# Rotary embedding kernel: all DMA traffic moved to one ordered sync queue, with pair-sized stores and loads and a simplified cast schedule

A Trainium2 kernel in Tile, reviewed for correctness before it was run.

## The reference

~~~python
import numpy as np
def setup_inputs():
    batch, seq, dim = 16, 512, 1024
    num_heads = 16
    return {
        "x": np.random.randn(batch, seq, dim).astype(np.float32),
        "cos": np.random.randn(seq, dim // num_heads // 2).astype(np.float32),
        "sin": np.random.randn(seq, dim // num_heads // 2).astype(np.float32),
        "num_heads": num_heads,
    }
def reference(x: np.ndarray, cos: np.ndarray, sin: np.ndarray, num_heads: int) -> np.ndarray:
    batch, seq, dim = x.shape
    head_dim = dim // num_heads
    half_dim = head_dim // 2
    x = x.reshape(batch, seq, num_heads, head_dim)
    x1, x2 = x[..., :half_dim], x[..., half_dim:]
    cos = cos[None, :, None, :]
    sin = sin[None, :, None, :]
    rotated = np.concatenate([
        x1 * cos - x2 * sin,
        x1 * sin + x2 * cos
    ], axis=-1)
    return rotated.astype(np.float32)
import numpy as _np_drawn
_drawn = setup_inputs
def setup_inputs():
    _np_drawn.random.seed(119921227)
    return _drawn()
~~~

## The kernel before

This version passed the check below.

~~~python
import dataclasses
from contextlib import ExitStack
import concourse.bass as bass
import concourse.tile as tile
from concourse import bass_utils, masks, mybir
from concourse._compat import with_exitstack
@with_exitstack
def kernel_body(
    ctx: ExitStack,
    tc: tile.TileContext,
    x: bass.AP,
    cos: bass.AP,
    sin: bass.AP,
    num_heads: int,
    out: bass.AP,
):
    nc = tc.nc
    P = nc.NUM_PARTITIONS
    batch, seq, dim = x.shape
    nh = num_heads
    hd = dim // nh
    half = hd // 2
    bf16 = mybir.dt.bfloat16
    f32 = mybir.dt.float32
    nb = 2
    nslabs = batch // nb
    rpp = nb * seq // P
    W = rpp * dim
    TP = seq // rpp
    TW = rpp * half
    out_flat = out.rearrange("b s h d -> b s (h d)")
    singles = ctx.enter_context(tc.tile_pool(name="singles", bufs=1))
    pairs = ctx.enter_context(tc.tile_pool(name="pairs", bufs=3))
    psum = ctx.enter_context(tc.tile_pool(
        name="psum", bufs=1, space=bass.MemoryType.PSUM))
    def view(t, offset, *dims):
        return dataclasses.replace(t, offset=t.offset + offset,
                                   ap=[t.ap[0], *[list(d) for d in dims]])
    places = [pairs.tile([P, 2 * W], f32, tag="pair", name="pair") for _ in range(3)]
    def here(s, n=1):
        return view(places[s // 2 % 3], s % 2 * W, (1, n * W))
    def there(t, s, n=1):
        return bass.AP(tensor=t.tensor, offset=t.offset + s // 2 * 2 * P * W + s % 2 * W,
                       ap=[[2 * W, P], [1, n * W]])
    def load(s, n=1):
        nc.sync.dma_start(out=here(s, n), in_=there(x, s, n))
    def store(s, n=1):
        nc.scalar.dma_start(out=there(out_flat, s, n), in_=here(s, n))
    load(0)
    cos_sb = singles.tile([TP, TW], f32, tag="cos_sb")
    sin_sb = singles.tile([TP, TW], f32, tag="sin_sb")
    for t, src in ((cos_sb, cos), (sin_sb, sin)):
        nc.scalar.dma_start(out=t, in_=bass.AP(
            tensor=src.tensor, offset=src.offset, ap=[[TW, TP], [1, TW]]))
    load(1)
    for p in range(2):
        nc.sync.dma_start(out=here(2, 2)[p::2], in_=there(x, 2, 2)[p::2])
    load(4, 2)
    pick = singles.tile([TP, 4 * P], bf16, tag="pick")
    nc.gpsimd.memset(pick, 0.0)
    for h in range(2):
        for g in range(2):
            part = view(pick, (2 * h + g) * P, (TP // 2, 2 * P // TP), (1, TP // 2))
            nc.gpsimd.affine_select(
                out=part, in_=part, compare_op=mybir.AluOpType.not_equal,
                fill=1.0 - 2.0 * g, base=-h, pattern=[[0, 2 * P // TP], [-2, TP // 2]],
                channel_multiplier=1)
    tab1 = singles.tile([TP, 2 * TW], bf16, tag="tab1")
    for i, t in enumerate((cos_sb, sin_sb)):
        nc.gpsimd.tensor_copy(out=view(tab1, i * TW, (1, TW)), in_=t)
    accs, tabs = [], []
    for h in range(2):
        acc = psum.tile([P, 2 * rpp * hd], f32, tag=f"acc{h}", name="acc")
        for i in range(2):
            for f in range(2):
                nc.tensor.matmul(
                    view(acc, i * rpp * hd + f * half, (hd, rpp), (1, half)),
                    view(pick, (2 * h + i * f) * P, (1, P)),
                    view(tab1, i * TW, (half, rpp), (1, half)),
                    start=True, stop=True)
        accs.append(acc)
        tabs.append(singles.tile([P, 2 * rpp * hd], bf16, tag=f"tab{h}", name="tab"))
    nc.vector.tensor_copy(out=tabs[0], in_=accs[0])
    passes = []
    for s in range(nslabs):
        r = 0
        for n in {0: (4, 4), nslabs - 1: (4, 2, 2)}.get(s, (rpp,)):
            passes.append((s, r, n))
            r += n
    def halves(u):
        s, r, n = u
        t = here(s).bitcast(bf16)
        return [view(t, (2 * r + i * n) * dim, (1, n * dim)) for i in range(2)]
    def cast(u):
        s, r, n = u
        copy(halves(u)[0], view(here(s), r * dim, (1, n * dim)))
    def copy(out, in_):
        tc.keep_in_program_order(nc.scalar.copy(out=out, in_=in_))
    ahead = list(passes)
    for _ in range(2):
        cast(ahead.pop(0))
    copy(tabs[1], accs[1])
    cast(ahead.pop(0))
    for i, u in enumerate(passes):
        s, r, n = u
        while ahead and len(passes) - len(ahead) < (i + 2 if s < nslabs - 2 else len(passes)):
            cast(ahead.pop(0))
        lo, up = halves(u)
        for t, a in ((up, 0), (lo, rpp * hd)):
            nc.vector.tensor_mul(
                out=t, in0=lo,
                in1=view(tabs[s % 2], a + r * hd, (hd, n), (0, nh), (1, hd)))
        nc.vector.tensor_add(
            out=up, in0=up, in1=view(lo, half, (hd, n * nh), (-half, 2), (1, half)))
        copy(view(here(s), r * dim, (1, n * dim)), up)
        if r + n == rpp:
            if s == 5:
                for p in range(2):
                    nc.scalar.dma_start(out=there(out_flat, 4, 2)[p::2], in_=here(4, 2)[p::2])
            elif s == 7:
                store(6, 2)
            elif s < 4:
                store(s)
            if s < 2:
                load(s + 6)
_INS = ['x', 'cos', 'sin', 'num_heads']
_OUTS = [((16, 512, 16, 64), 'float32')]
_NUMBERS = {'num_heads': 16}
def kernel(**inputs):
    import numpy as _np
    import concourse.bacc as _bacc
    import concourse.tile as _tile
    from concourse import mybir as _mybir
    from concourse.bass_utils import run_bass_kernel_spmd as _run
    nc = _bacc.Bacc("TRN2", target_bir_lowering=False, num_devices=1)
    arrays, args = {}, []
    for name in _INS:
        if name in _NUMBERS:
            args.append(_NUMBERS[name])
            continue
        a = _np.ascontiguousarray(inputs[name])
        if a.dtype.kind in "iu":
            a = a.astype(_np.int64)
        arrays[f"in_{name}_dram"] = a
        args.append(nc.dram_tensor(f"in_{name}_dram", a.shape, _mybir.dt.from_np(a.dtype), kind="ExternalInput").ap())
    for i, (shape, dtype) in enumerate(_OUTS):
        dt = _mybir.dt.from_np(_np.dtype(dtype))
        args.append(nc.dram_tensor(f"out_{i}_dram", shape, dt, kind="ExternalOutput").ap())
    with _tile.TileContext(nc) as tc:
        kernel_body(tc, *args)
    r = _run(nc, [arrays], core_ids=[0])
    got = tuple(r.results[0][f"out_{i}_dram"] for i in range(len(_OUTS)))
    return got[0]
~~~

## The change

Every DMA now goes out through one helper, `issue`, on the sync queue in program order, so the Scalar engine's queue carries only casts and copies. Stores move whole slab pairs of 64 KiB per partition. The first pair's store and the reload of its buffer are split into even and odd partitions, so that the reload of one half can start while the other half is still being stored. The lookahead list of casts is replaced by a direct rule: while slab s is computed, slab s+1 is cast.

~~~diff
--- before.py
+++ after.py
@@ -41,21 +41,23 @@
         return view(places[s // 2 % 3], s % 2 * W, (1, n * W))
     def there(t, s, n=1):
         return bass.AP(tensor=t.tensor, offset=t.offset + s // 2 * 2 * P * W + s % 2 * W,
                        ap=[[2 * W, P], [1, n * W]])
-    def load(s, n=1):
-        nc.sync.dma_start(out=here(s, n), in_=there(x, s, n))
-    def store(s, n=1):
-        nc.scalar.dma_start(out=there(out_flat, s, n), in_=here(s, n))
+    def issue(out, in_):
+        tc.keep_in_program_order(nc.sync.dma_start(out=out, in_=in_))
+    def load(s, n=1, parts=slice(None)):
+        issue(here(s, n)[parts], there(x, s, n)[parts])
+    def store(s, n=1, parts=slice(None)):
+        issue(there(out_flat, s, n)[parts], here(s, n)[parts])
+    EVEN, ODD = slice(0, P, 2), slice(1, P, 2)
     load(0)
     cos_sb = singles.tile([TP, TW], f32, tag="cos_sb")
     sin_sb = singles.tile([TP, TW], f32, tag="sin_sb")
     for t, src in ((cos_sb, cos), (sin_sb, sin)):
-        nc.scalar.dma_start(out=t, in_=bass.AP(
+        issue(t, bass.AP(
             tensor=src.tensor, offset=src.offset, ap=[[TW, TP], [1, TW]]))
     load(1)
-    for p in range(2):
-        nc.sync.dma_start(out=here(2, 2)[p::2], in_=there(x, 2, 2)[p::2])
+    load(2, 2)
     load(4, 2)
     pick = singles.tile([TP, 4 * P], bf16, tag="pick")
     nc.gpsimd.memset(pick, 0.0)
     for h in range(2):
@@ -95,35 +97,33 @@
         s, r, n = u
         copy(halves(u)[0], view(here(s), r * dim, (1, n * dim)))
     def copy(out, in_):
         tc.keep_in_program_order(nc.scalar.copy(out=out, in_=in_))
-    ahead = list(passes)
-    for _ in range(2):
-        cast(ahead.pop(0))
-    copy(tabs[1], accs[1])
-    cast(ahead.pop(0))
     for i, u in enumerate(passes):
         s, r, n = u
-        while ahead and len(passes) - len(ahead) < (i + 2 if s < nslabs - 2 else len(passes)):
-            cast(ahead.pop(0))
+        if i == 0:
+            cast(u)
+            cast(passes[1])
+            copy(tabs[1], accs[1])
+            cast(passes[2])
+        elif s > 0:
+            for v in passes:
+                if v[0] == s + 1:
+                    cast(v)
         lo, up = halves(u)
         for t, a in ((up, 0), (lo, rpp * hd)):
             nc.vector.tensor_mul(
                 out=t, in0=lo,
                 in1=view(tabs[s % 2], a + r * hd, (hd, n), (0, nh), (1, hd)))
         nc.vector.tensor_add(
             out=up, in0=up, in1=view(lo, half, (hd, n * nh), (-half, 2), (1, half)))
         copy(view(here(s), r * dim, (1, n * dim)), up)
-        if r + n == rpp:
-            if s == 5:
-                for p in range(2):
-                    nc.scalar.dma_start(out=there(out_flat, 4, 2)[p::2], in_=here(4, 2)[p::2])
-            elif s == 7:
-                store(6, 2)
-            elif s < 4:
-                store(s)
-            if s < 2:
-                load(s + 6)
+        if s == 1:
+            for act in (store, load):
+                for parts in (EVEN, ODD):
+                    act(0 if act is store else 6, 2, parts)
+        elif s % 2 and r + n == rpp:
+            store(s - 1, 2)
 _INS = ['x', 'cos', 'sin', 'num_heads']
 _OUTS = [((16, 512, 16, 64), 'float32')]
 _NUMBERS = {'num_heads': 16}
 def kernel(**inputs):
~~~

## The check

The check is the build for the chip, then a run in the instruction-level simulator with its race detector on. The run must end, and the outputs must be finite and agree with the reference within bounds. The ways it can end:

A. it passes
B. a data race: two accesses to the same memory (SBUF, PSUM or DRAM) that nothing orders, a PSUM bank conflict among them
C. a semaphore race: a wait that different increments can meet, or an increment or clear that is not ordered with a wait and can change what the wait sees
D. deadlock or hang: instructions wait on each other for ever, whether the build finds the cycle, the simulator stops, or the run times out
E. NaN or inf turns up in an output or on the way
F. wrong values: finite, but they differ from the reference by more than the check allows
G. a read of memory that was never written or still holds another tile's data, or an access out of bounds
H. the build refuses the kernel: no space, an operand or instruction that the hardware rules do not allow, or a check of the builder such as low-precision accumulation
I. the chip stops the program with an error

## The review, before the run

Sizes first: `rpp` = 8, `W` = 8192, `TP` = 64, `TW` = 256. Three pair tiles take 3 × 64 KiB = 192 KiB per partition and the singles about 8 KiB. That is about 200 KiB, under the roughly 208 KiB usable according to the Trainium skill's "SBUF — State Buffer". The two accumulators hold two PSUM banks each, on separate tags. The change touches none of this.

**Reuse of `places[0]` (highest risk).** Slabs 0 and 1 live there, and so do slabs 6 and 7. At `if s == 1` the order is store(0,2,EVEN), store(0,2,ODD), load(6,2,EVEN), load(6,2,ODD).
- Slab 1 has the single pass (1,0,8), so the block runs once. It comes after `copy(view(here(s), r * dim, (1, n * dim)), up)` for slab 1 and for both passes of slab 0.
- Each store reads bytes written by all three Scalar copies, so it waits for them.
- Each load overwrites what the store of the same parity reads. By the skill's "DMA: Bandwidth & Descriptors", being on one queue would not order the two data movements, but they use the same tile, so a completion wait is generated.
- EVEN load against ODD store touches disjoint partitions. If overlap tracking is coarser than that, the result is only an extra wait.
- The previous version already used `[p::2]` for a split load and a split store, and it passed the race detector. A split load over a split store of the same tile is new and deserves the least trust.

**Deadlock.** The sync queue now holds load 0, cos, sin, load 1, load 2-3, load 4-5, two stores, two loads, then stores of pairs 2, 4 and 6.
- The first blocking entry is store(0,2,EVEN). It needs slabs 0 and 1 finished, and those need loads 0 and 1, the tables and, because the cast of slab 2 is ahead of slab 1's output copy on the Scalar queue, load 2-3, all ahead of it.
- load(6) waits for stores directly ahead of it. store(2,2) sits behind load(6), but slabs 2 to 5 were loaded earlier and need nothing behind it.
- On the Scalar queue, slab 6 is cast at s = 5. It needs load(6), hence the output copies of slabs 0 and 1, which come earlier in that queue.
- Program order is a valid order for both queues, so there is no cycle. The three tiles of tag `pair` have three slots and never rotate.

**DMA semaphores.** There are 13 DMAs, six of them in flight at the start. With eight hardware lanes taken in turn, the ninth (load 6 EVEN) shares a lane with load 0. The tenth to thirteenth share with cos, sin, load 1 and load 2-3. Each earlier partner was consumed before the later DMA can issue, by way of casts, tables and stores. No wait can be met by the wrong increment.

**Casts.** There are 11 passes.
- i = 0 casts passes 0 and 1 (slab 0) and pass 2 (slab 1), with `copy(tabs[1], accs[1])` between, as before.
- i = 1 has s = 0 and casts nothing.
- s = 1 to 5 each cast the next slab's single pass. s = 6 casts slab 7's three passes. s = 7 finds no slab 8.
- Each pass is cast exactly once, before its `tensor_mul`. This matches the old Scalar order.

**Coverage.** Loads cover slabs 0, 1, 2-3, 4-5 and 6-7. Stores cover 0-1 as even and odd, then `store(s - 1, 2)` at s = 3, 5 and 7. At s = 7 the test `r + n == rpp` is true only for the last pass (6 + 2). No slab is missing or stored early.

**Indices.** `slice(0, P, 2)` and `slice(1, P, 2)` give 64 partitions each, the same as `p::2`. `slice(None)` is the identity on both sides. `here(6, 2)` maps to place 0 and `there` to pair 3. Rows of 64 KiB were already moved by `load(4, 2)` and `store(6, 2)`.

**Numerics.** The bf16 in-place layout, the tables and the Vector operations are unchanged.

**Builder.** `keep_in_program_order` was used only on Scalar copies and now takes DMA instructions. Its order agrees with the data dependencies. Rejecting a DMA, or weakening a data wait, would be a surprise in the builder.

Chances: A 87%, B 4%, C 2%, D 2%, E 0.5%, F 1%, G 1%, H 2%, I 0.5%.

Forecast: A.

## The result

The version passed the check. It also gave the right result on a Trainium2 chip.

## Which parts matter

Each of these was run through the same check:

- the change without its part at lines 53 to 57 (from `nc.scalar.dma_start(out=t, in_=bass.AP(`) of the kernel before: passed the check
- the change without its part at lines 116 to 125 (from `if r + n == rpp:`) of the kernel before: passed the check

## Why

The result is a pass, so the question is what keeps each risky place right.

**Reuse of `places[0]`.** Slabs 0 and 1 live in this tile, and `here(6, 2)` resolves to it again because 6 // 2 % 3 is 0. Three things must happen in turn:
- The Scalar copies write the f32 results of slabs 0 and 1.
- `store` reads them.
- `load` overwrites them.

The code traces them in that order. `copy(view(here(s), r * dim, (1, n * dim)), up)` stands above `if s == 1:`, and `for act in (store, load):` puts both stores before both loads. Dependencies are tracked over tile accesses, so each store waits for the copies and each load waits for the store of the same partitions. With (load, store) instead, the stores would have sent out slab 6 and 7 input as the results of slabs 0 and 1, which is wrong values (not run).

Being on one queue is not relied on for this work. The Trainium skill, in "DMA: Bandwidth & Descriptors", says that on one engine's queue a later completion shows that an earlier DMA has finished reading but not writing, that nothing orders DMAs across the 16 engines, and that only the full completion count means that all data has landed. `issue` therefore fixes issue order, while the tracked dependency supplies the wait.

**The block `if s == 1:` has no test of `r + n == rpp`.** It is safe because `{0: (4, 4), nslabs - 1: (4, 2, 2)}.get(s, (rpp,))` gives slab 1 one pass of 8 rows. Had slab 1 been split as slab 0 is, the block would have run after its first pass. It would have stored an unfinished half and then loaded slabs 6 and 7 over it (not run).

**Casts against the reload.** Slab 6 is cast in the trip with s = 5, because of `if v[0] == s + 1`. That is traced after the load of slabs 6 and 7 at s = 1, so the cast waits for that load. A cast traced before the load would have converted old bytes of the tile (not run). Counting all 11 passes, the new rule emits the casts and the copy of `tabs[1]` in the order the lookahead list gave.

**Two ordered queues.** On the sync queue, after the opening loads, the stores of slabs 0 and 1 come first, the load of slabs 6 and 7 next, and the stores of pairs 2, 4 and 6 last. On the Scalar queue, the output copies of slabs 0 and 1 come before the cast of slab 6.
- The cast waits for the load, the load for the stores, and the stores for the earlier copies.
- Every wait points backwards in code order, so there is no cycle.
- The three `pair` tiles have three slots, so no `pair` slot has to be released.

**Coverage.** `store(0, 2, parts)` runs for EVEN and ODD, and `store(s - 1, 2)` runs at s = 3, 5 and 7. At s = 7 it follows the last of three passes, by `r + n == rpp`. Both sides of a DMA take the same `parts`.

**The partial runs.** Two more runs passed: one without the part at lines 53 to 57 (table loads and the load of slabs 2 and 3), and one without the part at lines 116 to 125 (stores and reload). So neither part is needed to make the other pass, and no hidden dependence between them showed.

**Not settled.** The waits that the builder emitted are not shown. Neither is whether its tracking separates even from odd partitions, nor how DMAs are given their semaphores. If the tracking is coarser, the reload of even rows may wait for the odd store too, which costs time but not correctness.

## On a chip

The race detector found no fault, but nothing shown says whether it takes queue order for ordering, so the simulator pass alone does not settle whether a reload could land on a chip before the store of the bytes it replaces has finished reading. The Trainium skill's "DMA: Bandwidth & Descriptors" says that nothing orders DMAs across the 16 engines, so queue order alone is no guarantee of this, and that the full semaphore count marks a DMA's data as landed. Here a Trainium2 chip also gave the right result, though nothing shown says how many runs that covers.

## The review in hindsight

The forecast was right. The deciding step was the trace of `places[0]`: three Scalar copies, then the stores that read them, then the loads of the same parity, with the remark that one queue alone "would not order the two data movements". The deadlock step also held, because it named the sync order and the Scalar order and found every wait pointing backwards. "Slab 1 has the single pass (1,0,8), so the block runs once" closed a place where a missing guard could have hurt.

One step rests on something not shown: "eight hardware lanes taken in turn". The eight hardware DMA processors are documented, but the turn-taking is not shown here, so the pairing of the ninth to thirteenth DMA with earlier ones is an assumption. The conclusion did not depend on it alone, since Tile generates the semaphores.

## What to carry to other kernels

When DMAs are moved to one queue and a buffer is reloaded right after it is stored, do not count the queue as the ordering. Find the tracked access, or the completion wait, that makes the load wait for the store. Then list both queues in code order and check that every wait points to an earlier entry. Where a store or reload is tied to a loop index, count how many trips satisfy the condition.
